# A change to a kernel

A Trainium2 kernel in Tile. Each change is traced through the code before it is run; then its result is given, and at the end why.

## The inputs

From the reference program:

~~~python
D_MODEL = 2048
BATCH = 1
SEQ = 256
DEPTH = 1
CHUNK = 64
SB_HEADS = 8
SB_HEAD_DIM = 128
SB_WIDTH = SB_HEADS * SB_HEAD_DIM
Q_BLOCK = 128
SGU_GROUPS = 8
SGU_GROUP_DIM = 128
SGU_WIDTH = SGU_GROUPS * SGU_GROUP_DIM
SGU_BLOCK = 128
N_BRANCHES = 2
IN_COLS = 3 * SB_WIDTH + 2 * SGU_WIDTH + N_BRANCHES * D_MODEL
N_GROUPS = 4
EXPERTS_PER_GROUP = 8
N_EXPERTS = N_GROUPS * EXPERTS_PER_GROUP
TOP_K_INNER = 2
D_EXPERT = 512
EXPERT_BLOCK = 128
LN_EPS = 1e-5
DEEPNORM_ALPHA = (2.0 * DEPTH) ** 0.25
DEEPNORM_BETA = (8.0 * DEPTH) ** -0.25
kernel_name = "chunk_causal_hybrid_sb_sgu_hmoe_deepnorm"
_drawn_inputs = setup_inputs
def setup_inputs(seed: int = 0) -> dict:
    key = jax.random.key(seed)
    ks = jax.random.split(key, 24)
    f32 = jnp.float32
    d = D_MODEL
    def nrm(k, shape, scale):
        return jax.random.normal(k, shape, f32) * scale
    return {
        "x": nrm(ks[0], (BATCH, SEQ, d), 1.0),
        "c": nrm(ks[1], (BATCH, d), 1.0),
        "w_ada": nrm(ks[2], (DEPTH, d, 6 * d), d ** -0.5),
        "b_ada": nrm(ks[3], (DEPTH, 6 * d), 0.01),
        "w_in": nrm(ks[4], (DEPTH, d, IN_COLS), d ** -0.5),
        "sgu_w": nrm(ks[5], (DEPTH, SGU_GROUPS, SGU_BLOCK, SGU_BLOCK), 0.5 * SGU_BLOCK ** -0.5),
        "sgu_b": 1.0 + nrm(ks[6], (DEPTH, SGU_GROUPS, SGU_BLOCK), 0.02),
        "sgu_ln_g": 1.0 + nrm(ks[7], (DEPTH, SGU_WIDTH), 0.02),
        "sgu_ln_b": nrm(ks[8], (DEPTH, SGU_WIDTH), 0.02),
        "w_proj_a": nrm(ks[9], (DEPTH, SB_WIDTH, d), SB_WIDTH ** -0.5),
        "w_proj_b": nrm(ks[10], (DEPTH, SGU_WIDTH, d), SGU_WIDTH ** -0.5),
        "w_out": nrm(ks[11], (DEPTH, d, d), DEEPNORM_BETA * d ** -0.5),
        "ln1_g": 1.0 + nrm(ks[12], (DEPTH, d), 0.02),
        "ln1_b": nrm(ks[13], (DEPTH, d), 0.02),
        "w_group": nrm(ks[14], (DEPTH, d, N_GROUPS), d ** -0.5),
        "b_group": nrm(ks[15], (DEPTH, N_GROUPS), 0.01),
        "w_router": nrm(ks[16], (DEPTH, d, N_EXPERTS), d ** -0.5),
        "b_router": nrm(ks[17], (DEPTH, N_EXPERTS), 0.01),
        "w_gate": nrm(ks[18], (DEPTH, N_EXPERTS, d, D_EXPERT), d ** -0.5),
        "w_up": nrm(ks[19], (DEPTH, N_EXPERTS, d, D_EXPERT), d ** -0.5),
        "w_down": nrm(ks[20], (DEPTH, N_EXPERTS, D_EXPERT, d), DEEPNORM_BETA * D_EXPERT ** -0.5),
        "ln2_g": 1.0 + nrm(ks[21], (DEPTH, d), 0.02),
        "ln2_b": nrm(ks[22], (DEPTH, d), 0.02),
    }
def setup_inputs(seed=0):
    import zlib
    import numpy as np
    out = dict(_drawn_inputs(seed))
    spreads = {}
    factors = {'b_ada': 4.654,
     'sgu_b': 8.0,
     'sgu_ln_g': 36.078,
     'sgu_ln_b': 36.112,
     'b_group': 64.0,
     'b_router': 19.984,
     'ln2_g': 7.489,
     'ln2_b': 7.803}
    for name, (base, spread) in spreads.items():
        noise = np.random.default_rng([zlib.crc32(name.encode()), seed]).standard_normal(out[name].shape)
        drawn = base * np.exp(spread * noise) if base else spread * noise
        out[name] = __import__('jax').numpy.asarray(drawn.astype(out[name].dtype))
    for name, factor in factors.items():
        out[name] = (out[name] * factor).astype(out[name].dtype)
    return out
~~~

## The kernel

This version passes the check below. Parts that the changes do not touch are left out, as marked.

~~~python
import math
from contextlib import ExitStack
import concourse.bass as bass
import concourse.tile as tile
from concourse import mybir
from concourse._compat import with_exitstack
F32 = mybir.dt.float32
F32R = mybir.dt.float32r
I32 = mybir.dt.int32
AF = mybir.ActivationFunctionType
ALU = mybir.AluOpType
AX = mybir.AxisListType
D = 2048
KT = 16
NT = 2
T = 256
H = 8
G = 8
NE = 32
EPS = 1e-5
ALPHA = 2.0 ** 0.25
FAR = 1000.0
NST = 4
NW = 6
NM8 = 8
NMORE = 2
ADA3 = (2, 1, 0, 0, 1, 1, 0, 1, 1, 1)
ADAM = (1, 1, 1, 1, 1, 1, 1, 1, 2, 1, 1, 1, 1, 1, 1, 1)
ADAO = (1, 1, 1, 1)
# ... lines 30 to 33 left out
HEADA = (1,) * 8
SLOTS = 512 + 64
WIDE = range(2, 26, 4)
@with_exitstack
def trunk_kernel(ctx, tc, x, c_t, w_ada1, w_ada2, b_ada, b_adac, w_in, sgu_wt, sgu_b, sgu_ln, w_pr, w_o, w_r, b_r,
                 w_gu, w_down, ln1_c, ln1_g, ln1_b, ln2_g, ln2_b, out):
    nc = tc.nc
    E = mybir.EngineType
    ctx.enter_context(tc.manual_schedule(engines={E.SP, E.Pool}))
    cp = ctx.enter_context(tc.tile_pool(name="consts", bufs=1))
    wk = ctx.enter_context(tc.tile_pool(name="work", bufs=1))
    ps = ctx.enter_context(tc.tile_pool(name="psum", bufs=1, space=bass.MemoryType.PSUM))
    V, S, P, TE = nc.vector, nc.scalar, nc.gpsimd, nc.tensor
    def m8(name, dt=F32):
        return wk.tile([128, D], dt, name=name, tag="m8", bufs=NM8)
    def w8(name, dt=F32):
        return wk.tile([128, D], dt, name=name, tag="w", bufs=NW)
    def k4(name, dt=F32):
        return wk.tile([128, 1024], dt, name=name, tag="k4", bufs=1)
    def k2(name, dt=F32):
        return wk.tile([128, 512], dt, name=name, tag="k2", bufs=4)
    def k1(name, dt=F32):
        return wk.tile([128, 256], dt, name=name, tag="k1", bufs=5)
    def pa(name):
        return ps.tile([128, 512], F32, name=name, tag="pa", bufs=4)
    def pb(name):
        return ps.tile([128, 512], F32, name=name, tag="pb", bufs=4)
    def blocks(t, n=4):
        return [t[:, 512 * i:512 * (i + 1)] for i in range(n)]
    def row_bcast(v):
        return bass.AP(tensor=v.tensor, offset=v.offset, ap=[[0, 128], [1, D]])
    ring = [cp.tile([128, D], F32, name=f"ring{i}") for i in range(NST)]
    at = [0]
    def chunk(src, cond=None):
        t = ring[at[0] % len(ring)]
        at[0] += 1
        dst = t if len(src.shape) == 2 else t.rearrange("p (a b) -> p a b", a=src.shape[1])
        if cond is None:
            nc.sync.dma_start(dst, src)
        else:
            nc.sync.dma_start(dst, src, cond=cond)
        return t
    nT = [m8(f"nT{i}") for i in range(2)]
    X = [m8(f"x{n}") for n in range(NT)]
    vt, sut, qT, kT_ = m8("vt"), m8("sut"), m8("qT"), m8("kT")
    l1c = sut[:, :2 * KT].rearrange("p (a k) -> p a k", a=2)
    cact = cp.tile([128, KT], F32, name="cact")
    S.dma_start(cact, c_t)
    S.dma_start(l1c, ln1_c)
    bcol = cp.tile([128, 6 * KT], F32, name="bcol")
    brc = cp.tile([36, 1], F32, name="brc")
    lnc = cp.tile([128, 2, G], F32, name="lnc")
    wr = cp.tile([128, KT, 39], F32, name="wr")
    ones = cp.tile([128, 128], F32, name="ones")
    V.memset(ones, 1.0)
    V.memset(wr[:, :, 38:39], 1.0)
    before = cp.tile([128, 128], F32, name="before")
    P.affine_select(before, ones, [[1, 128]], ALU.is_gt, 0.0, base=0, channel_multiplier=-1)
    notbefore = cp.tile([128, 128], F32, name="notbefore")
    V.tensor_scalar(notbefore, before, -1.0, 1.0, op0=ALU.mult, op1=ALU.add)
    ident = cp.tile([128, 128], F32, name="ident")
    P.affine_select(ident, ones, [[1, 128]], ALU.is_equal, 0.0, base=0, channel_multiplier=-1)
    quart = cp.tile([128, 1], F32, name="quart")
# ... lines 97 to 99 left out
    eps = cp.tile([128, 1], F32, name="eps")
    V.memset(eps, EPS)
    desc = cp.tile([128, 8], F32, name="desc")
    P.iota(desc, pattern=[[-1, 8]], base=8, channel_multiplier=0, allow_small_or_imprecise_dtypes=True)
    slotc = cp.tile([128, 11], F32, name="slotc")
# ... lines 105 to 113 left out
    place = cp.tile([32, NE], F32, name="place")
    V.memset(place[:, 0:1], NE - 1.0)
    for c0, c1, st, base, by in ((1, 2, 1, 6, 1), (2, 26, 4, 0, 1), (3, 27, 4, 7, 3), (4, 27, 4, 8, 3), (5, 27, 4, 9, 3),
                                 (26, 32, 1, 25, 1)):
        P.iota(place[:, c0:c1:st], pattern=[[by, (c1 - c0 + st - 1) // st]], base=base, channel_multiplier=0,
               allow_small_or_imprecise_dtypes=True)
    erow = cp.tile([32, NE], F32, name="erow")
    P.iota(erow, pattern=[[1, NE]], base=0, channel_multiplier=0, allow_small_or_imprecise_dtypes=True)
    ecol = cp.tile([32, 2], F32, name="ecol")
    P.iota(ecol, pattern=[[0, 2]], base=0, channel_multiplier=1, allow_small_or_imprecise_dtypes=True)
    V.memset(erow[:, 0:1], 1e6)
    V.memset(ecol[0:1, 1:2], 1e6)
    csg = cp.tile([128, KT], F32, name="csg")
    S.activation(csg, cact, AF.Silu)
    def stats(parts, name):
        st = wk.tile([128, 4, 6], F32, name=f"st_{name}", tag="st", bufs=4)
        for i, p in enumerate(parts):
            V.bn_stats(st[:, i], p)
        return moments(st, len(parts), name)
    def moments(st, n, name):
        mv = wk.tile([128, 4], F32, name=f"mv_{name}", tag="mv", bufs=4)
        V.bn_aggr(mv[:, 0:2], st[:, :n])
        S.activation(mv[:, 3:4], mv[:, 1:2], AF.Sqrt, bias=eps)
        V.reciprocal(mv[:, 2:3], mv[:, 3:4])
        return mv
    def norm_x():
        means = []
        for n in range(NT):
            mv = stats(blocks(X[n]), f"x{n}")
            V.tensor_scalar(X[n][:, :256], X[n][:, :256], mv[:, 0:1], mv[:, 2:3], op0=ALU.subtract, op1=ALU.mult)
            means.append(mv)
        for n in range(NT):
            mv = means[n]
            V.tensor_scalar(X[n][:, 256:], X[n][:, 256:], mv[:, 0:1], mv[:, 2:3], op0=ALU.subtract, op1=ALU.mult)
    def run_idle(to, n):
        for i in range(n):
            TE.matmul(to[:, :128], ones, ones, start=True, stop=True)
    def turn_x(kp):
        pt = pb(f"pt{kp}")
        for k in range(2):
            for n in range(NT):
                TE.transpose(pt[:, k * 256 + n * 128:k * 256 + (n + 1) * 128],
                             X[n][:, (2 * kp + k) * 128:(2 * kp + k + 1) * 128], ident)
        S.copy(nT[kp // 4][:, (kp % 4) * 512:(kp % 4 + 1) * 512], pt)
    def split(w):
        wh, wl = w8("wh", F32R), w8("wl", F32R)
        S.copy(wh, w)
        V.tensor_sub(wl, w, wh)
        return wh, wl
    def split_out(dh, dl, src):
        S.copy(dh, src)
        V.tensor_sub(dl, src, dh)
    def mm3(acc, lh, ll, rh, rl, first, last):
        TE.matmul(acc, lh, rh, start=first, stop=False)
        TE.matmul(acc, lh, rl, start=False, stop=False)
        TE.matmul(acc, ll, rh, start=False, stop=last)
    big = wk.tile([128, KT * SLOTS], F32R, name="hT", tag="big", bufs=1)
    hh, hl = big[:, :2 * D], big[:, 2 * D:4 * D]
    def hT(part, kt, c0=0, c1=256):
        return part[:, kt * 256 + c0:kt * 256 + c1]
    w_at = [0]
    early = []
    def in_chunk():
        i = w_at[0]
        w_at[0] += 1
        return split(early.pop(0) if early else chunk(w_in[i]))
    def row_part(accs, parts, kts, w, c0, first, last, begins=False):
        wh, wl = parts
        if begins:
# ... lines 183 to 188 left out
        for k, kt in enumerate(kts):
# ... lines 190 to 193 left out
    def col_part(accs, parts, kts, w, c0):
        wh, wl = parts
        for t in range(4):
            for k, kt in enumerate(kts):
                s = slice(k * w + c0 + t * 128, k * w + c0 + (t + 1) * 128)
                mm3(accs[t // 2][:, (t % 2) * 256:(t % 2 + 1) * 256], wh[:, s], wl[:, s], hT(hh, kt), hT(hl, kt),
                    k == 0, kt == kts[-1])
    def col_tile(name, parts=None):
        wh, wl = parts or in_chunk()
        acc = pa(name)[:, :256]
        for kt in range(KT):
            s = slice(kt * 128, (kt + 1) * 128)
            mm3(acc, wh[:, s], wl[:, s], hT(hh, kt), hT(hl, kt), kt == 0, kt == KT - 1)
        return acc
    cols = {n: cp.tile([128, KT], F32, name=n) for n in ("sh1", "sc1", "sh2", "sc2")}
    held = {}
    def ada_part(v, src, k0, wd, on_pe=False):
        on_pe = on_pe or v == 1
        pg = pb(f"pg{v}")
        comp = k2(f"comp{v}")[:, :wd]
        for i, a in enumerate(src):
            w = a if any(a is t for t in held.values()) else chunk(a)
            for k in range(D // wd):
                kt = D // wd * i + k
                col, ws = csg[:, kt:kt + 1], w[:, wd * k:wd * (k + 1)]
                if on_pe:
                    j = kt % 4
                    TE.matmul(pg[32 * j:32 * j + 32, :wd], col.to_broadcast([128, 32]), ws, start=kt < 4, stop=kt >= 12)
                elif kt == 0:
                    V.tensor_scalar(comp, ws, col, None, op0=ALU.mult)
# ... lines 224 to 228 left out
        if on_pe:
            S.copy(comp, pg[:, :wd])
        if held:
            yield
        if on_pe:
            pg = pb("pcols")
        for b in range(nb):
            TE.matmul(pg[:, b:b + 1], comp[:, b * 128:(b + 1) * 128], quart if on_pe else ones[:, 0:1],
                      start=True, stop=True)
        V.scalar_tensor_tensor(cols["sc1" if v == 1 else "sh1"][:, k0:k0 + nb], pg[:, 0:nb], float(v == 1),
                               bcol[:, v * KT + k0:v * KT + k0 + nb], op0=ALU.add, op1=ALU.add)
        yield
    def ada_half(f):
        for v in range(2):
            yield from ada_part(v, [w_ada1[v, 0, 2 * f + c] for c in range(2)], 2 * f, 256, True)
    def ada_stage(s):
        for v in range(2):
            yield from ada_part(v, [w_ada1[v, s, c] for c in range(4)], 4 * s, 512, s == 1)
    vtv = vt.rearrange("p (n c) -> p n c", n=NT)
    sva = [[pa(f"sv{g}{n}") for n in range(NT)] for g in range(2)]
    def park(dst, acc, first):
        if first:
            S.copy(dst, acc)
        else:
            V.tensor_add(dst, dst, acc)
    def in_stage(kts):
# ... lines 255 to 261 left out
        for kt in kts:
            t = nT[kt // 8][:, (kt % 8) * 256:(kt % 8 + 1) * 256]
            V.tensor_scalar(t, t, cols["sc1"][:, kt:kt + 1], cols["sh1"][:, kt:kt + 1], op0=ALU.mult, op1=ALU.add)
            split_out(hT(hh, kt), hT(hl, kt), t)
            if first and kt == 0:
                S.copy(wh[:, 1024:], w0[:, 1024:])
        V.tensor_sub(wl, w0, wh)
        coming, left = (wh, wl), 10 * 512 // w
        for dst in (None, sut, qT, kT_, vtv):
            for g in range(2):
                c0 = g * 512 % w
                if c0 == 0:
                    parts, left = coming, left - 1
                    coming = in_chunk() if left else None
                if dst is None:
                    row_part(sva[g], parts, kts, w, c0, first, last, first and g == 0)
                else:
                    accs = [pb(f"a{g}{n}") for n in range(2)]
                    if dst is vtv:
                        row_part(accs, parts, kts, w, c0, True, True)
                    else:
                        col_part(accs, parts, kts, w, c0)
                    for n in range(2):
                        park(dst[:, n, g * 512:(g + 1) * 512] if dst is vtv else
                             dst[:, (2 * g + n) * 512:(2 * g + n + 1) * 512], accs[n], first)
                yield
    gate1, gate2 = [None], [None]
    def ada_steps():
        for v in (2, 3, 4, 5):
# ... lines 291 to 294 left out
            for h in range(2):
                acc = k4(f"acc{v}")
                for a in range(8):
                    w = chunk(w_ada2[v - 2, h, a])
                    for k in range(2):
                        c, ws = csg[:, 2 * a + k:2 * a + k + 1], w[:, 1024 * k:1024 * (k + 1)]
                        if a == 0 and k == 0:
                            V.tensor_scalar(acc, ws, c, None, op0=ALU.mult)
                        else:
                            V.scalar_tensor_tensor(acc, ws, c, acc, op0=ALU.mult, op1=ALU.add)
                    yield
                pg = pb(f"pg{v}")
                if v in (2, 5):
                    for i in range(2):
                        j = 2 * h + i
                        TE.matmul(pg[32 * j:32 * j + 32, :], ones[:, :32], acc[:, 512 * i:512 * (i + 1)],
                                  start=True, stop=True)
                    V.tensor_add(comp[64 * h:64 * h + 64], comp[64 * h:64 * h + 64], pg[64 * h:64 * h + 64])
                    if h == 1:
                        (gate1 if v == 2 else gate2)[0] = comp
                else:
                    for b in range(8):
                        TE.matmul(pg[:, b:b + 1], acc[:, 128 * b:128 * (b + 1)], ones[:, 0:1], start=True, stop=True)
                    V.scalar_tensor_tensor(cols["sh2" if v == 3 else "sc2"][:, 8 * h:8 * h + 8], pg[:, 0:8],
                                           float(v == 4), bcol[:, v * KT + 8 * h:v * KT + 8 * h + 8],
                                           op0=ALU.add, op1=ALU.add)
                yield
    ada_it = ada_steps()
    def ada_step(n=1):
        for _ in range(n):
            next(ada_it, None)
    def grow(extra):
        nonlocal ring
        r = at[0] % len(ring)
        ring = ring[r:] + ring[:r] + extra
        at[0] = 0
    def shrink(gone):
        nonlocal ring
        r = at[0] % len(ring)
        ring = [t for t in ring[r:] + ring[:r] if not any(t is g for g in gone)]
        at[0] = 0
    def pull(n):
        for _ in range(n):
            next(ahead, None)
    nc.sync.dma_start(X[0], x[:128])
    nc.sync.dma_start(X[1], x[128:])
    held = {(v, c): chunk(w_ada1[v, 0, c]) for v, c in ((0, 0), (1, 0), (0, 1), (1, 1))}
# ... lines 342 to 349 left out
    run_idle(pb("idle"), 34)
    shift, scale = [ada_part(v, [held[v, c] for c in range(2)], 0, 256, True) for v in range(2)]
    turn_x(0)
    kst, lsum, gb = bcol[:, 32:37], bcol[:, 37:42], bcol[:, 80:96]
# ... lines 354 to 357 left out
    next(shift)
    next(scale)
    plsum = pb("plsum")
    TE.matmul(plsum[:, 0:3], ones, lsum[:, 0:3], start=True, stop=True)
# ... lines 362 to 368 left out
    next(shift)
    next(scale)
    next(shift)
    next(scale)
    TE.matmul(plsum[:, 4:6], ones, lsum[:, 3:5], start=True, stop=True)
    V.tensor_scalar(kst[:, 3:5], plsum[:, 4:6], 1.0 / D, None, op0=ALU.mult)
# ... lines 375 to 380 left out
    next(shift)
    next(scale)
    held.clear()
    turn_x(4)
# ... lines 385 to 387 left out
    nc.sync.dma_start(brc, b_r)
    more = [m8(f"ringa{i}") for i in range(NMORE)]
    grow(more)
    for kts, ahead, pace in (((0, 1), ada_half(1), PACE0), ((2, 3), ada_stage(1), PACE2),
                             (range(4, 8), ada_stage(2), PACE1), (range(8, 12), ada_stage(3), PACE3)):
        for i, _ in enumerate(in_stage(kts)):
            pull(pace[i])
            if kts[0] == 0 and i < 3:
                turn_x(5 + i)
        begin.close()
    shrink(more)
    sgu = m8("sgu")
    wst = sgu[:, :1024].rearrange("p (g t) -> p g t", g=G)
    bsg = sgu[:, 1024:].rearrange("p (g t) -> p g t", g=G)
# ... lines 402 to 405 left out
    def more_in(n):
        for i in range(n):
            next(last)
            ada_step(ADA3[n_in[0]])
            n_in[0] += 1
    more_in(4)
    V.memset(wst[64:128, :, 0:64], 0.0)
    for i in range(2):
        prs = pb(f"prs{i}")
        TE.matmul(prs, ones, sgu[:, i * 512:(i + 1) * 512], start=True, stop=True)
        for g in range(4 * i, 4 * i + 4):
            V.scalar_tensor_tensor(bsg[:, g], prs[:, (g - 4 * i) * 128:(g - 4 * i + 1) * 128], lnc[:, 1, g:g + 1],
                                   bsg[:, g], op0=ALU.mult, op1=ALU.add)
    sv = m8("sv")
    svv = sv.rearrange("p (n c) -> p n c", n=NT)
    for n in range(NT):
# ... lines 422 to 428 left out
    more_in(4)
    obh, obl = m8("obh", F32R), m8("obl", F32R)
    for g in range(G):
        pm = pb("pm")[:, :256]
# ... lines 433 to 440 left out
    more_in(2)
    oah, oal = m8("oah", F32R), m8("oal", F32R)
    qscale = 128.0 ** -0.5
    scr = m8("scr")
    tall = [[scr[:, 768 * (b % 2) + 384 * i:768 * (b % 2) + 384 * (i + 1)] for i in range(2)] for b in range(4)]
    for b in range(4):
        tall[b] += [t[:, 512 * b:512 * b + 384] for t in (qT, kT_)]
    def head_z(b):
        for i in range(2):
            h = 2 * b + i
            q, k = qT[:, h * 256:(h + 1) * 256], kT_[:, h * 256:(h + 1) * 256]
            z[i] = pb("z")[:, :384]
            TE.matmul(z[i][:, :256], k[:, :128], q, start=True, stop=True)
            TE.matmul(z[i][:, 256:], k[:, 128:], q[:, 128:], start=True, stop=True)
    def head_exp(b):
        for i in range(2):
            S.activation(tall[b][i], z[i], AF.Copy, scale=qscale)
            S.activation(tall[b][2 + i], z[i], AF.Abs, scale=qscale)
        for i in range(2):
            S.activation(tall[b][2 + i], tall[b][2 + i], AF.Exp, scale=-1.0)
    def head_ln(b):
        for i in range(2):
            zs, r = tall[b][i], tall[b][2 + i]
            S.activation(r, r, AF.Ln, bias=1.0)
            V.scalar_tensor_tensor(r, zs, 0.0, r, op0=ALU.max, op1=ALU.add)
            diag = r.rearrange("p (b t) -> p b t", b=3)[:, 0:3:2]
            V.tensor_mul(diag, diag, before[:, None, :].to_broadcast([128, 2, 128]))
    def head_sum(b):
        for i in range(2):
            zs, sp = tall[b][i], tall[b][2 + i]
            cs = pb("cs")[:, :384]
            TE.matmul(cs[:, :256], notbefore, sp[:, :256], start=True, stop=False, skip_group_check=True)
            TE.matmul(cs[:, 128:256], ones, sp[:, 256:], start=False, stop=True, skip_group_check=True)
            TE.matmul(cs[:, 256:], notbefore, sp[:, 256:], start=True, stop=True, skip_group_check=True)
            V.tensor_sub(zs, zs, cs)
            dg = zs.rearrange("p (b t) -> p b t", b=3)[:, 0:3:2]
            V.scalar_tensor_tensor(dg, notbefore[:, None, :].to_broadcast([128, 2, 128]), -1e30, dg, op0=ALU.mult,
                                   op1=ALU.add)
    def head_weights(b):
        for i in range(2):
            S.activation(tall[b][i], tall[b][i], AF.Exp)
    def head_out(b):
        for i in range(2):
            h, w = 2 * b + i, tall[b][i]
            o = pb("o")[:, :256]
            TE.matmul(o, vtv[:, 0, h * 128:(h + 1) * 128], w[:, :256], start=True, stop=False, skip_group_check=True)
            TE.matmul(o[:, 128:], vtv[:, 1, h * 128:(h + 1) * 128], w[:, 256:], start=False, stop=True,
                      skip_group_check=True)
            split_out(oah[:, h * 256:(h + 1) * 256], oal[:, h * 256:(h + 1) * 256], o)
# ... lines 490 to 517 left out
    heads.close()
    mh = [m8(f"mh{i}", F32R) for i in range(2)]
    ml = [m8(f"ml{i}", F32R) for i in range(2)]
    def mT(part, kt, c0=0, c1=256):
        return part[kt // 8][:, (kt % 8) * 256 + c0:(kt % 8) * 256 + c1]
    for i in range(KT):
# ... lines 524 to 532 left out
        for b, (oh, ol, sg) in enumerate(((oah, oal, sa), (obh, obl, sb))):
            acc = pa(f"pr{i}{b}")[:, :256]
            for k in range(8):
                s = slice((b * 8 + k) * 128, (b * 8 + k + 1) * 128)
                t = slice(k * 256, (k + 1) * 256)
                mm3(acc, wh[:, s], wl[:, s], oh[:, t], ol[:, t], k == 0, k == 7)
            V.tensor_mul(sg, sg, acc)
# ... lines 540 to 542 left out
    big = wk.tile([128, KT * SLOTS], F32, name="tl", tag="big", bufs=1)
    t_ = [big[:, n * D:(n + 1) * D] for n in range(NT)]
    l1g, l1b = big[:, 2 * D:3 * D], big[:, 3 * D:4 * D]
    for n in range(NT):
        S.dma_start(t_[n], x[n * 128:(n + 1) * 128])
    S.dma_start(l1g, row_bcast(ln1_g))
    S.dma_start(l1b, row_bcast(ln1_b))
    g1 = m8("g1")
    def gate1_rows(j):
        pe = pb("pe")
        TE.matmul(pe, ident[32 * j:32 * j + 32, 32 * j:32 * j + 1].to_broadcast([32, 128]),
                  gate1[0][32 * j:32 * j + 32, :], start=True, stop=True)
        S.copy(g1[:, j * 512:(j + 1) * 512], pe)
    dummy = cp.tile([128, 1], F32, name="dummy")
    st1 = [wk.tile([128, 4, 6], F32, name=f"st_t{n}", tag="st", bufs=4) for n in range(NT)]
    s4 = bcol[:, 58:66].rearrange("p (n g) -> p n g", n=NT)
    mvt = bcol[:, 86:94].rearrange("p (n a) -> p n a", n=NT)
    def residual(g, n, acc):
        s = slice(g * 512, (g + 1) * 512)
        V.tensor_mul(acc, acc, g1[:, s])
        V.scalar_tensor_tensor(t_[n][:, s], t_[n][:, s], ALPHA, acc, op0=ALU.mult, op1=ALU.add)
        V.bn_stats(st1[n][:, g], t_[n][:, s])
    def gained(g, n):
        s = slice(g * 512, (g + 1) * 512)
        tg = k2("tg") if g < 3 else last_g[:, 512 * n:512 * (n + 1)]
        V.tensor_mul(tg, t_[n][:, s], l1g[:, s])
        S.activation(tg, tg, AF.Square, scale=D ** -0.5, accum_out=s4[:, n, g:g + 1])
    plT = pb("plT")[:39, :256]
    def turn(kp):
        pt = pb(f"ptr{kp}")
        for k in range(2):
            for n in range(NT):
                TE.transpose(pt[:, k * 256 + n * 128:k * 256 + (n + 1) * 128],
                             t_[n][:, (2 * kp + k) * 128:(2 * kp + k + 1) * 128], ident)
        tT = k2("tT")
        S.copy(tT, pt)
        return tT
    def route(kp, tT):
        for k in range(2):
            kt = 2 * kp + k
            TE.matmul(plT, wr[:, kt], tT[:, k * 256:(k + 1) * 256], start=kt == 0, stop=kt == KT - 1)
    c4 = cp.tile([36, 4], F32, name="c4")
    rowc = cp.tile([128, 4, 36], F32, name="rowc")
    def fold_shift():
        pr0 = pb("pr0")
        for kt in range(KT):
            TE.matmul(pr0[:36, 0:1], wr[:, kt, :36], cols["sh2"][:, kt:kt + 1], start=kt == 0, stop=kt == KT - 1)
        V.tensor_add(c4[:, 3:4], pr0[:36, 0:1], brc)
        V.tensor_mul(wr[:, :, :36], wr[:, :, :36], cols["sc2"][:, :, None].to_broadcast([128, KT, 36]))
    def fold_scale():
        pr1 = pb("pr1")
        for kt in range(KT):
            TE.matmul(pr1[:36, 0:3], wr[:, kt, :36], wr[:, kt, 36:39], start=kt == 0, stop=kt == KT - 1)
        V.tensor_copy(c4[:, 0:3], pr1[:36, 0:3])
        V.tensor_mul(wr[:, :, :36], wr[:, :, :36], wr[:, :, 37:38].to_broadcast([128, KT, 36]))
        V.tensor_scalar(wr[:, :, 38], gb, 2.0 / D, None, op0=ALU.mult)
        V.tensor_scalar(wr[:, :, 36], wr[:, :, 37], 1.0 / D, None, op0=ALU.mult)
        V.scalar_tensor_tensor(wr[:, :, 37], wr[:, :, 37], -2.0 / D, wr[:, :, 37], op0=ALU.mult, op1=ALU.mult)
    def fold_rows():
        prc = pb("prc")
        for i in range(4):
            TE.transpose(prc[:, i * 64:i * 64 + 36], c4[:, i:i + 1].to_broadcast([36, 128]), ident[:36, :36])
        V.tensor_copy(rowc, prc[:, :256].rearrange("p (i e) -> p i e", i=4)[:, :, :36])
    for g in range(4):
        accs = [pa(f"y{g}{n}") for n in range(NT)]
        for q in range(4):
            wh, wl = split(chunk(w_o[g * 4 + q]))
            for n in range(NT):
                for k in range(4):
                    kt = 4 * q + k
                    s = slice(k * 512, (k + 1) * 512)
                    mm3(accs[n], mT(mh, kt, n * 128, n * 128 + 128), mT(ml, kt, n * 128, n * 128 + 128),
                        wh[:, s], wl[:, s], kt == 0, kt == KT - 1)
            ada_step(ADAO[g])
            if q == 2:
                gate1_rows(g)
            if g < 2 and q in (1, 3):
                (fold_shift, int, fold_scale, fold_rows)[2 * g + q // 2]()
        if g < 3:
# ... lines 622 to 624 left out
        if g == 2:
            S.activation(dummy, st1[1][:, 2, 0:1], AF.Sqrt, bias=eps, scale=0.0)
        if g > 0:
            for kp in (2 * g - 2, 2 * g - 1):
                route(kp, turn(kp))
    ctx.enter_context(tc.manual_schedule(engines={E.PE, E.Activation, E.DVE}))
    xa = [w8(f"xa{n}") for n in range(NT)]
    nh = [m8(f"nh{n}", F32R) for n in range(NT)]
    nl = [m8(f"nl{n}", F32R) for n in range(NT)]
    nst = at[0] % NST
    ring = ring[nst:] + ring[:nst]
    ring += [w8(f"ringw{i}") for i in range(4)] + [m8(f"ringm{i}") for i in range(4)]
    at[0] = 0
    def sources(e):
        return [w_gu[e, c] for c in range(8)] + [w_down[e, j * 128:(j + 1) * 128] for j in range(4)]
    def load(src, cond=None, new=()):
        t = [chunk(a, None if c in new else cond) for c, a in enumerate(src)]
        return t[:8], t[8:]
    def some(i):
        return nc.sync.value_load(cnt[:1, CS + i:CS + i + 1], min_val=0, max_val=T) > 0
    def load_place(i):
        e = nc.sync.value_load(cnt[:1, ES + i:ES + i + 1], min_val=0, max_val=NE - 1)
        return load([a.rearrange("a p c -> (a p) c") for a in sources(bass.ds(e, 1))], some(i), (8, 9) if i == 1 else ())
    w0 = sources(0)
    first_weights = load(w0[7::-1] + w0[8:])
    first_weights = first_weights[0][::-1], first_weights[1]
    rows = bcol[:, 78:86].rearrange("p (a n) -> p a n", a=4)
    nm2, r2, nb, mr = rows[:, 0], rows[:, 1], rows[:, 2], rows[:, 3]
    mt, rt1 = mvt[:, :, 0], mvt[:, :, 2]
    def moments_t(n):
        V.bn_aggr(mvt[:, n, 0:2], st1[n])
        S.activation(mvt[:, n, 3:4], mvt[:, n, 1:2], AF.Sqrt, bias=eps)
    def norm(b, n):
        s = slice(512 * b, 512 * (b + 1))
        V.scalar_tensor_tensor(xa[n][:, s], t_[n][:, s], mt[:, n:n + 1], l1g[:, s], op0=ALU.subtract, op1=ALU.mult)
        V.scalar_tensor_tensor(xa[n][:, s], xa[n][:, s], rt1[:, n:n + 1], l1b[:, s], op0=ALU.mult, op1=ALU.add)
    def normed(b, n):
        s = slice(512 * b, 512 * (b + 1))
        for dst in (nh[n], t_[n]):
            S.activation(dst[:, s], xa[n][:, s], AF.Identity, bias=nb[:, n:n + 1], scale=r2[:, n:n + 1])
    def second():
        s1, s2, s3 = [pl[:, :128].rearrange("p (n e) -> p n e", n=NT)[:, :, 36 + i] for i in range(3)]
# ... lines 667 to 670 left out
        V.tensor_reduce(s4s, s4, axis=AX.X, op=ALU.add)
# ... lines 672 to 680 left out
        V.tensor_scalar(a, a, kst[:, 4:5], 0.0, op0=ALU.add, op1=ALU.max)
        S.activation(w, a, AF.Sqrt, bias=eps)
    def part(n):
        V.scalar_tensor_tensor(tmp[:, n], rowc[:, 1], mr[:, n:n + 1], rowc[:, 0], op0=ALU.mult, op1=ALU.add)
    def logits(n):
        V.scalar_tensor_tensor(tmp[:, n], rowc[:, 2], nm2[:, n:n + 1], tmp[:, n], op0=ALU.mult, op1=ALU.add)
        V.scalar_tensor_tensor(lg[:, n], pl[:, n * 64:n * 64 + 36], rt1[:, n:n + 1], tmp[:, n], op0=ALU.mult, op1=ALU.add)
    def rt(shape, name):
        return wk.tile([128] + shape, F32, name=name, tag=name)
# ... lines 690 to 715 left out
    P.iota(ioslot, pattern=[[1, 512]], base=0, channel_multiplier=0, allow_small_or_imprecise_dtypes=True)
# ... lines 717 to 729 left out
    def first_max(vals, w, name):
        m = rt([NT, 1], name + "m")
        V.tensor_reduce(m, vals, axis=AX.X, op=ALU.max)
        oh = rt([NT, w], name + "o")
        V.tensor_tensor(oh, vals, m.to_broadcast([128, NT, w]), op=ALU.is_equal)
        V.tensor_mul(oh, oh, desc[:, None, :w].to_broadcast([128, NT, w]))
        f = rt([NT, 1], name + "f")
        V.tensor_reduce(f, oh, axis=AX.X, op=ALU.max)
        V.tensor_tensor(oh, oh, f.to_broadcast([128, NT, w]), op=ALU.is_equal)
        return m, oh
    gl = lg[:, :, 0:4]
    gm, go = first_max(gl, 4, "g")
    gob = go[:, :, :, None].to_broadcast([128, NT, 4, 8])
    el = rw[:, 0].rearrange("p n (g e) -> p n g e", g=4)
    V.tensor_mul(el, lg[:, :, 4:36].rearrange("p n (g e) -> p n g e", g=4), gob)
    ig = rt([NT, 8], "ig")
    V.tensor_reduce(ig, el.rearrange("p n g e -> p n e g"), axis=AX.X, op=ALU.add)
    m1, o1 = first_max(ig, 8, "e1")
    ig2 = rt([NT, 8], "ig2")
# ... lines 749 to 760 left out
    pk = pb("pk")
    TE.matmul(pk[:, :96], before, eh.rearrange("p a e -> p (a e)"), start=True, stop=False, skip_group_check=True)
    TE.matmul(pk[:, 32:64], ones, eh[:, 0], start=False, stop=False, skip_group_check=True)
    TE.matmul(pk[:, :96], cntT, before[:NE, None, :NE].to_broadcast([NE, 3, NE]), start=False, stop=True,
              skip_group_check=True)
    for n in range(NT):
# ... lines 767 to 769 left out
    V.tensor_tensor(ge, gl, gm.to_broadcast([128, NT, 4]), op=ALU.subtract)
    S.activation(ge, ge, AF.Exp)
    w2 = rt([NT, 1], "w2")
    V.tensor_sub(w2, m2, m1)
    S.activation(w2, w2, AF.Exp)
    def low(i):
        for n in range(NT):
            s = slice(512 * i, 512 * (i + 1))
            V.tensor_sub(nl[n][:, s], t_[n][:, s], nh[n][:, s])
    low(3)
    pos = pk[:, :64].rearrange("p (n e) -> p n e", n=NT)
    for k in range(2):
        V.tensor_mul(pp[:, k], ee[:, k], pos)
    p2 = rt([2, NT], "p2")
    V.tensor_reduce(p2, pp, axis=AX.X, op=ALU.add)
    hot = k4("hot", F32R)
    for n in range(NT):
        ht = k2("ht")
        V.tensor_scalar(ht, ioslot, p2[:, 0, n:n + 1], None, op0=ALU.is_equal)
        V.scalar_tensor_tensor(hot[:, n * 512:(n + 1) * 512], ioslot, p2[:, 1, n:n + 1], ht, op0=ALU.is_equal,
                               op1=ALU.add)
    cnt = cp.tile([128, 5 * NE + 8], I32, name="cnt")
    CS, FS, ES, LS, AS, VM, WS = 0, NE, 2 * NE, 3 * NE, 4 * NE, 5 * NE, 5 * NE + 2
    first = rt([NE], "first")
    V.tensor_copy(first, pk[:, 64:96])
    kr, kc = bcol[:32, :NE], bcol[:32, NE:NE + 4]
    srt = notbefore[:32].rearrange("p (a e) -> p a e", a=4)
    V.scalar_tensor_tensor(kr, pk[:NE, 96:128], float(NE), erow, op0=ALU.mult, op1=ALU.subtract)
    V.scalar_tensor_tensor(kc[:, 0:1], cntT[:, 0:1], float(NE), ecol[:, 1:2], op0=ALU.mult, op1=ALU.subtract)
    V.tensor_tensor(srt[:, 0], pk[:NE, 64:96], ident[:NE, :NE], op=ALU.mult)
    V.tensor_scalar(kr, kr, kc[:, 0:1], None, op0=ALU.is_gt)
    V.tensor_reduce(kc[:, 2:3], srt[:, 0], axis=AX.X, op=ALU.add)
    V.tensor_reduce(kc[:, 1:2], kr, axis=AX.X, op=ALU.add)
    for j, v in ((1, kc[:, 2:3]), (0, cntT[:, 0:1]), (2, ecol[:, 0:1])):
        V.tensor_scalar(srt[:, j], place, kc[:, 1:2], v, op0=ALU.is_equal, op1=ALU.mult)
    V.tensor_scalar(srt[:, 3], place, kc[:, 1:2], None, op0=ALU.is_equal)
    def by_place():
        psrt = pb("psrt")
        TE.matmul(psrt[:, :96], ones[:NE], srt[:, 0:3].rearrange("p a e -> p (a e)"), start=True, stop=True)
        V.tensor_copy(cnt[:, :3 * NE], psrt[:, :96])
        V.tensor_scalar(cnt[:, WS:WS + 6], psrt[:, NE + 2:NE + 26:4], 32.0, 512.0, op0=ALU.add, op1=ALU.min)
    xs = big.rearrange("p (k s) -> p k s", k=KT)
    def left_over():
        lv = pp[:, 0]
        V.tensor_scalar(lv[:, 0], cnt[:, CS:CS + NE], 32.0, None, op0=ALU.is_gt)
        V.memset(lv[:, 0, 2:26:4], 0.0)
        V.tensor_scalar(lv[:, 1], cnt[:, CS:CS + NE], 96.0, None, op0=ALU.is_gt)
        V.tensor_copy(cnt[:, LS:LS + NE], lv[:, 0])
        V.tensor_add(lv[:, 1], lv[:, 1], lv[:, 0])
        V.tensor_copy(cnt[:, AS:AS + NE], lv[:, 1])
        V.tensor_reduce(lv[:, 0, 1:2], lv[:, 1], axis=AX.X, op=ALU.max)
        V.tensor_tensor(lv[:, 0, 0:1], lv[:, 0, 1:2], cnt[:, CS + 28:CS + 29], op=ALU.max)
        V.tensor_copy(cnt[:, VM:VM + 2], lv[:, 0, 0:2])
    def gather(kt):
        pg = pb("pgat")
        s = slice(kt * 128, (kt + 1) * 128)
        for n in range(NT):
            TE.matmul(pg, nh[n][:, s], hot[:, n * 512:(n + 1) * 512], start=n == 0, stop=False)
            TE.matmul(pg, nl[n][:, s], hot[:, n * 512:(n + 1) * 512], start=False, stop=n == NT - 1)
        if kt % 2:
            V.tensor_scalar(xs[:, kt, :512], pg, cols["sc2"][:, kt:kt + 1], cols["sh2"][:, kt:kt + 1], op0=ALU.mult,
                            op1=ALU.add)
        else:
            S.activation(xs[:, kt, :512], pg, AF.Identity, bias=cols["sh2"][:, kt:kt + 1],
                         scale=cols["sc2"][:, kt:kt + 1])
    rwe = k2("rwe")
    rwT = k2("rwT")
    def weights():
        pg_ = rt([NT, 1], "pgrp")
        V.tensor_reduce(pg_, ge, axis=AX.X, op=ALU.add)
        V.reciprocal(pg_, pg_)
        w1 = rt([NT, 1], "w1")
        V.tensor_scalar(w1, w2, 1.0, None, op0=ALU.add)
        V.reciprocal(w1, w1)
        V.tensor_mul(w1, w1, pg_)
        V.tensor_mul(w2, w2, w1)
        V.tensor_mul(pp[:, 0], ee[:, 0], w1.to_broadcast([128, NT, NE]))
        V.tensor_mul(pp[:, 1], ee[:, 1], w2.to_broadcast([128, NT, NE]))
        V.tensor_add(rw[:, 1], pp[:, 0], pp[:, 1])
        far = rt([NT, NE], "far")
        V.tensor_scalar(far, eh[:, 0:2], -FAR, FAR, op0=ALU.mult, op1=ALU.add)
        V.tensor_tensor(far, far, first[:, None, :].to_broadcast([128, NT, NE]), op=ALU.subtract)
        V.tensor_tensor(rw[:, 0], pos, far, op=ALU.add)
    def weights_turned():
        prt = pb("prt")
        for a in range(2):
            for n in range(NT):
                TE.transpose(prt[:32, a * 256 + n * 128:a * 256 + (n + 1) * 128], rw[:, a, n], ident)
        V.tensor_copy(rwe[:32], prt[:32, :])
        pro = pb("pro")
        TE.matmul(pro[:32], srt[:, 3], rwe[:32], start=True, stop=True)
        V.tensor_copy(rwT[:32], pro[:32, :])
    misc, y4 = m8("misc"), m8("y4")
    g64 = misc[:, :1024].rearrange("p (b c) -> p b c", b=2)
    xnb = [misc[:, 1024 + 512 * i:1536 + 512 * i].rearrange("p (k s) -> p k s", k=KT) for i in range(2)]
    ring[8:8] = [m8(f"ringl{i}") for i in range(2)]
    at[0] = 0
    def gate2_halves():
        for b in range(2):
            for h in range(2):
                j = 2 * b + h
                for r in range(2):
                    S.copy(g64[64 * h + 32 * r:64 * h + 32 * r + 32, b], gate2[0][32 * j:32 * j + 32, :])
    xw = k4("xw").rearrange("p (k s) -> p k s", k=KT)
    def slot_rows(psl, col, sl=None):
        sl = k1("sl") if sl is None else sl
        V.tensor_scalar(sl, psl[:, :256], slotc[:, col:col + 1], None, op0=ALU.is_equal)
        V.tensor_mul(sl, sl, psl[:, 256:])
        return sl
    def expert(gu, dn, narrow=None, wide=None, order=range(8), before_c=None, in_chain=None, own=None):
        def gate_up(acc, tiles, x, c, k, i):
            w = gu[c].rearrange("p (k a f) -> p k a f", k=2, a=2)[:, k]
            m = 128 // tiles
            f = 512 // tiles
            for j in range(tiles):
                TE.matmul(acc[m * j:m * j + m, :2 * f].rearrange("p (a f) -> p a f", a=2), x[:, 2 * c + k],
                          w[:, :, f * j:f * (j + 1)], start=i + k == 0, stop=i + k == 8)
        def hidden(acc, w):
            sg, hb, hbT = [own[0][:, 256 * i:256 * (i + 1)] for i in range(3)] if own else \
                (k1("sg"), k1("hb"), k1("hbT"))
            S.activation(sg[:, :w], acc[:, :w], AF.Silu)
            V.tensor_mul(hb[:, :w], sg[:, :w], acc[:, w:2 * w])
            return hb, hbT
        def turned(hb, hbT, w):
            pt = pa("ptr")
            for i in range(w // 128):
                TE.transpose(pt[:, i * 128:(i + 1) * 128], hb[:, i * 128:(i + 1) * 128], ident)
            S.copy(hbT[:, :w], pt[:, :w])
            return hbT
        pn = narrow and pa("pgun")
        pw = wide and pa("pguw")
        for i, c in enumerate(order):
            if before_c:
                before_c(i)
            for k in range(2):
                if narrow:
                    gate_up(pn, 4, narrow[0], c, k, i)
            for k in range(2):
                if wide:
                    gate_up(pw, 2, xw, c, k, i)
        hn = narrow and hidden(pn, 128)
        hw = wide and hidden(pw, 256)
        extra = in_chain and in_chain()
        if wide:
            psl = wide[0]()
        hn = narrow and turned(*hn, 128)
        hw = wide and turned(*hw, 256)
        if wide:
            sl = [slot_rows(psl, wide[1] + h, own and own[0][:, 1024 + 256 * h:1280 + 256 * h]) for h in range(2)]
        pdn = narrow and pa("pdn")
        pdw = wide and [pb(f"pdw{b}") for b in range(2)]
        for j in range(4):
            for n in range(4):
                d = dn[j][:, 512 * n:512 * (n + 1)]
                if narrow:
                    TE.matmul(pdn[32 * n:32 * n + 32, :], hn[:, 32 * j:32 * j + 32], d, start=j == 0, stop=j == 3)
            for n in range(4):
                d = dn[j][:, 512 * n:512 * (n + 1)]
                if wide:
                    l = hw[:, (j % 2) * 128 + 64 * (j // 2):(j % 2) * 128 + 64 * (j // 2) + 64]
                    TE.matmul(pdw[n // 2][64 * (n % 2):64 * (n % 2) + 64, :], l, d, start=j == 0, stop=j == 3)
        if wide:
            ys = []
            for b in range(2):
                y = own[1][:, 512 * b:512 * (b + 1)] if own else k2("yw")
                V.tensor_mul(y, pdw[b], g64[:, b])
                ys.append(y)
            for n in range(NT):
                for j in range(4):
                    po = pb("po")
                    TE.matmul(po, sl[j % 2][:, n * 128:(n + 1) * 128], ys[j // 2], start=True, stop=True)
                    s = xa[n][:, 512 * j:512 * (j + 1)]
                    V.tensor_add(s, s, po)
        if narrow:
            el = narrow[1]
            if el is None:
                yl = k2("yl")
                V.tensor_mul(yl, pdn, gate2[0])
                return extra, yl
            for n in range(4):
                V.tensor_mul(y4[32 * el:32 * el + 32, 512 * n:512 * (n + 1)], pdn[32 * n:32 * n + 32, :],
                             gate2[0][32 * n:32 * n + 32, :])
        return extra
    def sel_rows(lhs):
        psl = pb("psl")
        TE.matmul(psl, lhs, rwT[:32], start=True, stop=True)
        return psl
    def rows0(c):
        if c == 0:
            norm(2, 0)
            normed(2, 0)
            gather(15)
            norm(2, 1)
            normed(2, 1)
            by_place()
            gather(14)
            low(2)
        if c in (0, 1):
            for n in range(NT):
                norm(1 - c, n)
                normed(1 - c, n)
        if c in (1, 2):
            low(2 - c)
        if c == 2:
            for n in range(NT):
                S.activation(xa[n], xa[n], AF.Copy, scale=ALPHA)
        if c == 3:
            P.memset(xs[:, :, 512:], 0.0)
            P.memset(y4, 0.0)
        if c < 7:
            gather(13 - 2 * c)
            gather(12 - 2 * c)
        if c == 2:
            weights()
        if c == 5:
            weights_turned()
        if c == 6:
            left_over()
    def leftovers():
        r, own = ring, (y4, misc[:, 1024:])
        with tc.For_i(0, NE, 1) as i:
            va = nc.values_load(cnt[:1, bass.ds(i + AS, 1)], min_val=0, max_val=2)
            with tc.If(va > 0):
                es = nc.sync.value_load(cnt[:1, bass.ds(i + ES, 1)], min_val=0, max_val=NE - 1)
                for t, src in zip(r, sources(bass.ds(es, 1))):
                    nc.sync.dma_start(t, src.rearrange("a p c -> (a p) c"))
                ev = nc.vector.value_load(cnt[:1, bass.ds(i + ES, 1)], min_val=0, max_val=NE - 1)
                rc = wk.tile([128, 2, NT], F32, name="rc", tag="rc")
                V.tensor_copy(rc, rw[:, :, :, bass.ds(ev, 1)].rearrange("p a n e -> p a (n e)"))
                def rows():
                    psl = pb("pslf")
                    for n in range(NT):
                        for a in range(2):
                            TE.transpose(psl[:, a * 256 + n * 128:a * 256 + (n + 1) * 128],
                                         rc[:, a, n:n + 1].to_broadcast([128, 128]), ident)
                    return psl
                def rest(j):
                    off = 32 + 64 * j
                    f = nc.vector.value_load(cnt[:1, bass.ds(i + FS, 1)], min_val=0, max_val=512 - off - 1)
                    V.tensor_copy(xw, xs[:, :, bass.ds(f + off, 64)])
                    expert(r[:8], r[8:], None, (rows, 1 + 2 * j), own=own)
                vl = nc.values_load(cnt[:1, bass.ds(i + LS, 1)], min_val=0, max_val=1)
                with tc.If(vl > 0):
                    rest(0)
                vc = nc.values_load(cnt[:1, bass.ds(i + CS, 1)], min_val=0, max_val=T)
                with tc.If(vc > 96):
                    rest(1)
                    with tc.If(vc > 160):
                        rest(2)
                        with tc.If(vc > 224):
                            rest(3)
        for n in range(NT):
            for b in range(4):
                s = xa[n][:, 512 * b:512 * (b + 1)]
                V.tensor_reduce(s12[:, 0, n, b:b + 1], s, axis=AX.X, op=ALU.add)
                squares(n, b, s, pb("sq"))
    expert(*first_weights, (xs[:, :, :32], 0), order=range(7, -1, -1), before_c=rows0)
    gate2_halves()
    s12 = bcol[:, 40:56].rearrange("p (a n b) -> p a n b", a=2, n=NT)
    nsh = bcol[:, 56:58]
    V.tensor_scalar(nsh, nm2, ALPHA, None, op0=ALU.mult)
    def squares(n, b, s, to):
        S.activation(to, s, AF.Square, bias=nsh[:, n:n + 1], accum_out=s12[:, 1, n, b:b + 1])
    def add_four(sl, y=None, rows=128):
        for n in range(NT):
            for b in range(4):
                po = pb("po")
                s = xa[n][:, 512 * b:512 * (b + 1)]
                if y is None:
                    TE.matmul(po, sl[:rows, n * 128:(n + 1) * 128], y4[:rows, 512 * b:512 * (b + 1)], start=True,
                              stop=True)
                else:
                    r = slice(32 * b, 32 * b + 32)
                    TE.matmul(po, sl[r, n * 128:(n + 1) * 128], y[r], start=True, stop=True)
                V.scalar_tensor_tensor(s, po, 1.0, s, op0=ALU.mult, op1=ALU.add, accum_out=s12[:, 0, n, b:b + 1])
                squares(n, b, s, po)
    def at_place(i, in_chain=None, alone=False):
        gu, dn = load_place(i)
        f = nc.gpsimd.value_load(cnt[:1, FS + i:FS + i + 1], min_val=0, max_val=512)
        P.tensor_copy(xnb[i % 2], xs[:, :, bass.ds(f, 32)])
        wide = None
        if i in WIDE:
            f = nc.gpsimd.value_load(cnt[:1, WS + i // 4:WS + i // 4 + 1], min_val=32, max_val=512)
            P.tensor_copy(xw, xs[:, :, bass.ds(f, 64)])
            wide = lambda: sel_rows(ident[:32, i:i + 1].to_broadcast([32, 128])), 1
        return expert(gu, dn, (xnb[i % 2], None if alone else i % 4), wide, in_chain=in_chain)
    def group(q):
        def sel_four():
            t = k1("selt")[:32, :128]
            V.tensor_copy(t.rearrange("p (e s) -> p e s", s=32), ident[:32, 4 * q:4 * q + 4, None].to_broadcast([32, 4, 32]))
            return sel_rows(t)
        for i in range(max(1, 4 * q), 4 * q + 3):
            psl = at_place(i, sel_four if i == 26 else None)
        if q == 6:
            add_four(slot_rows(psl, 0), rows=96)
            tc.mark_branch_hint_location("rare", hint="LikelyTaken", engines=(E.PE, E.Activation, E.DVE))
            sl, yl = at_place(27, lambda: slot_rows(sel_rows(ident[:32, 27:28].to_broadcast([32, 128])), 0), alone=True)
            S.activation(dummy, eps, AF.Sqrt)
            add_four(sl, yl)
# ... lines 1069 to 1073 left out
    def moments_2():
        V.tensor_reduce(m12, s12, axis=AX.X, op=ALU.add)
        V.scalar_tensor_tensor(mv[:, 1], m12[:, 0], 1.0 / D, nsh, op0=ALU.mult, op1=ALU.add)
        V.tensor_scalar(mv[:, 0], m12[:, 0], 1.0 / D, None, op0=ALU.mult)
        V.tensor_mul(mv[:, 1], mv[:, 1], mv[:, 1])
        V.scalar_tensor_tensor(mv[:, 2], m12[:, 1], 1.0 / D, mv[:, 1], op0=ALU.mult, op1=ALU.subtract)
        S.activation(mv[:, 3], mv[:, 2], AF.Sqrt, bias=eps)
        V.reciprocal(mv[:, 3], mv[:, 3])
    l2 = []
    def load_l2():
        nonlocal ring
        for v in (ln2_g, ln2_b):
            l2.append(chunk(row_bcast(v)))
        r = at[0] % len(ring)
        ring = ring[r:] + ring[:r - 2]
        at[0] = 0
    for q in range(5):
# ... lines 1091 to 1108 left out
    for n in range(NT):
        for b in range(4):
            t = xa[n][:, 512 * b:512 * (b + 1)]
            V.scalar_tensor_tensor(t, t, mv[:, 0, n:n + 1], l2g[b], op0=ALU.subtract, op1=ALU.mult)
            V.scalar_tensor_tensor(t, t, mv[:, 3, n:n + 1], l2b[b], op0=ALU.mult, op1=ALU.add)
            if b % 2 or n and b > 1:
                c0 = 512 * b if n and b > 1 else 512 * b - 512
                (nc.sync if b % 2 else nc.scalar).dma_start(out[n * 128:(n + 1) * 128, c0:512 * (b + 1)],
                                                            xa[n][:, c0:512 * (b + 1)])
def _lay(i):
    import numpy as np
    def a(name):
        return np.asarray(i[name])
    w = a("w_in")[0]
    def turned(c0, n):
        return w[:, c0:c0 + n * 128].reshape(16, 128, n, 128).transpose(2, 1, 0, 3).reshape(n, 128, 2048)
    def rows(m, c0, n):
        return m[:, c0:c0 + n * 512].reshape(4, 4, 128, n, 512).transpose(3, 0, 2, 1, 4).reshape(n * 4, 128, 2048)
# ... lines 1127 to 1151 left out
def kernel(**inputs):
    import concourse.bacc as _bacc
    from concourse.bass_utils import run_bass_kernel_spmd as _run
    nc = _bacc.Bacc("TRN2", target_bir_lowering=False, num_devices=1)
    arrays = {f"in_{n}": v for n, v in _lay(inputs).items()}
    args = [nc.dram_tensor(n, v.shape, mybir.dt.from_np(v.dtype), kind="ExternalInput").ap()
            for n, v in arrays.items()]
    args.append(nc.dram_tensor("out_0", (256, 2048), F32, kind="ExternalOutput").ap())
    with tile.TileContext(nc) as tc:
        trunk_kernel(tc, *args)
    r = _run(nc, [arrays], core_ids=[0])
    return r.results[0]["out_0"].reshape(1, 256, 2048)
~~~

## The check

Each version is built for the chip and then run in the instruction-level simulator with its race detector on. The run must end, and the outputs must be finite and agree with the reference within bounds. A version can fail by a data race, a semaphore race, a deadlock, NaN or inf, wrong values, a read of memory that it has not written, or a refusal by the build. The simulator fills memory that was never written with NaN and refuses most reads of bytes that still belong to an earlier tile. Tile gives a tile its slot at its first write; tiles of one tag take their slots in the order in which the code first writes them, while other ready work may be reordered; a deadlock over slots is found when the kernel is built.

## Change 1, to the kernel above

~~~diff
--- before.py
+++ after.py
@@ -809,6 +809,7 @@
         V.tensor_copy(cnt[:, :3 * NE], psrt[:, :96])
         V.tensor_scalar(cnt[:, WS:WS + 6], psrt[:, NE + 2:NE + 26:4], 32.0, 512.0, op0=ALU.add, op1=ALU.min)
     xs = big.rearrange("p (k s) -> p k s", k=KT)
+    x0 = big[:, KT * (SLOTS - 32):].rearrange("p (k s) -> p k s", k=KT)
     def left_over():
         lv = pp[:, 0]
         V.tensor_scalar(lv[:, 0], cnt[:, CS:CS + NE], 32.0, None, op0=ALU.is_gt)
@@ -820,6 +821,13 @@
         V.tensor_reduce(lv[:, 0, 1:2], lv[:, 1], axis=AX.X, op=ALU.max)
         V.tensor_tensor(lv[:, 0, 0:1], lv[:, 0, 1:2], cnt[:, CS + 28:CS + 29], op=ALU.max)
         V.tensor_copy(cnt[:, VM:VM + 2], lv[:, 0, 0:2])
+    def gather_0(kt):
+        pg = pb("pgat0")[:, :32]
+        s = slice(kt * 128, (kt + 1) * 128)
+        for n in range(NT):
+            TE.matmul(pg, nh[n][:, s], hot[:, n * 512:n * 512 + 32], start=n == 0, stop=False)
+            TE.matmul(pg, nl[n][:, s], hot[:, n * 512:n * 512 + 32], start=False, stop=n == NT - 1)
+        S.activation(x0[:, kt], pg, AF.Identity, bias=cols["sh2"][:, kt:kt + 1], scale=cols["sc2"][:, kt:kt + 1])
     def gather(kt):
         pg = pb("pgat")
         s = slice(kt * 128, (kt + 1) * 128)
@@ -958,11 +966,11 @@
         if c == 0:
             norm(2, 0)
             normed(2, 0)
-            gather(15)
+            gather_0(15)
             norm(2, 1)
             normed(2, 1)
             by_place()
-            gather(14)
+            gather_0(14)
             low(2)
         if c in (0, 1):
             for n in range(NT):
@@ -970,15 +978,11 @@
                 normed(1 - c, n)
         if c in (1, 2):
             low(2 - c)
-        if c == 2:
-            for n in range(NT):
-                S.activation(xa[n], xa[n], AF.Copy, scale=ALPHA)
         if c == 3:
-            P.memset(xs[:, :, 512:], 0.0)
             P.memset(y4, 0.0)
         if c < 7:
-            gather(13 - 2 * c)
-            gather(12 - 2 * c)
+            gather_0(13 - 2 * c)
+            gather_0(12 - 2 * c)
         if c == 2:
             weights()
         if c == 5:
@@ -1023,7 +1027,15 @@
                 s = xa[n][:, 512 * b:512 * (b + 1)]
                 V.tensor_reduce(s12[:, 0, n, b:b + 1], s, axis=AX.X, op=ALU.add)
                 squares(n, b, s, pb("sq"))
-    expert(*first_weights, (xs[:, :, :32], 0), order=range(7, -1, -1), before_c=rows0)
+    def some_rows():
+        for kt in range(4):
+            gather(kt)
+    expert(*first_weights, (x0, 0), order=range(7, -1, -1), before_c=rows0, in_chain=some_rows)
+    for kt in range(4, KT):
+        gather(kt)
+    P.memset(xs[:, :, 512:], 0.0)
+    for n in range(NT):
+        S.activation(xa[n], xa[n], AF.Copy, scale=ALPHA)
     gate2_halves()
     s12 = bcol[:, 40:56].rearrange("p (a n b) -> p a n b", a=2, n=NT)
     nsh = bcol[:, 56:58]
~~~

### Trace

1. The diff, in order.
 - New view `x0`: the last 512 fp32 columns of `big`, read as `[128, 16, 32]`.
 - New `gather_0(kt)`: four matmuls of 32 columns into a `pb` tile, then an ACT write of `x0[:, kt]`.
 - `rows0` calls `gather_0` for all 16 `kt`. It loses the ALPHA scaling of `xa` and the memset of `xs[:, :, 512:]`, and keeps `P.memset(y4, 0.0)` at c == 3.
 - New `some_rows`: `gather(0..3)` as expert 0's `in_chain`. Expert 0 now takes `x0`.
 - After expert 0 come `gather(4..15)`, the `xs` memset and the ALPHA scaling.

2. Extent of `x0`. KT*(SLOTS-32) = 16*544 = 8704 and 16*576 = 9216, so it covers columns 8704..9216, 512 in all = 16*32. The older contents of `big` are `t_[0]` 0..2048, `t_[1]` 2048..4096, `l1g` 4096..6144 and `l1b` 6144..8192. Does a `gather_0` write land on live data? No: 8704 is above 8192.

3. Does `x0` collide with `xs`? `xs[:, 15]` is 8640..9216, so `gather(15)` writes 8640..9152 over `x0` rows kt 0..13, and the memset covers 9152..9216, `x0` rows 14 and 15. Both follow expert 0's `gate_up` reads in the code, inside the same tile, so the dependency is tracked. `gather(14)` ends at 8576. Closed.

4. Is `x0` written before each read? At i = 0, c is 7, kt 14 and 15; `rows0(0)` has written 15, 14, 13, 12. At i = 3, c is 4, kt 8 and 9; `rows0(2)` wrote 9 and 8. At i = 7, c is 0, kt 0 and 1; `rows0(6)` wrote both. Every row is present.

5. Are the `nh`/`nl` pieces ready? kt 12..15 need block 3: `low(3)` is done earlier. kt 8..11 need block 2: `low(2)` is in `rows0(0)`, used from `rows0(1)`. kt 4..7 need block 1: `low(1)` at c == 1, used at c == 3. kt 0..3 need block 0: `low(0)` at c == 2, used at c == 5. Closed.

6. Do `gather(0..3)` overwrite `t_` too early? They write columns 0..2240, which hold `t_[0]` and the start of `t_[1]`. The last printed reader is `low(0)` at c == 2, ahead of `in_chain`. Moving the ALPHA copy is also harmless here: `xa` is read by `normed` up to c == 1, and `add_four` comes later.

7. Operand legality. `gather_0` uses the F32R operands of `gather` with a narrower moving operand, writes 32 fp32 columns of one PSUM bank, and ACT reads PSUM and writes SBUF. `x[:, 2*c+k]` is a contiguous `[128, 32]` stationary. Closed.

8. The slots of tag `m8` (`NM8 = 8`). `gather` now runs later, so `nh` and `nl` live longer. Who holds m8 during expert 0? `nh` takes 2, `nl` 2, and `ringm0..3` 4: eight. `first_weights` writes 12 chunks over a ring of 4 + 4 + 4 tiles, so all four `ringm` tiles are written, and they stay in `ring` for later experts and `leftovers`. `g1`, `mh` and `ml` had to be released for these eight to fit. No ninth slot exists.

9. Who needs a ninth? `y4 = m8("y4")` is first written by `P.memset(y4, 0.0)` at c == 3. It can take a slot only when one of `nh0`, `nh1`, `nl0`, `nl1` is released. Every call of `gather` reads all four:
 `TE.matmul(pg, nh[n][:, s], hot[...])` and `TE.matmul(pg, nl[n][:, s], hot[...])` for n in 0, 1.
 Their last reader used to be `gather(0)` at c == 6, before expert 0 finished its gate and up products. Pool merely stood still until then. Now the last reader is `gather(15)`, after expert 0.

10. Does anything before `gather(15)` need `y4`? Expert 0 has `narrow = (x0, 0)`, so `el` is 0 and not None, and the end of `expert` runs four times
 `V.tensor_mul(y4[32 * el:32 * el + 32, ...], pdn[...], gate2[0][...])`.
 These DVE writes follow the Pool memset of the same tile, and they precede `gather(4)` in the code.

11. Could DVE go past them? `ctx.enter_context(tc.manual_schedule(engines={E.PE, E.Activation, E.DVE}))` is in force, so the three engines keep the written order; the Trainium skill's PSUM page also calls the VectorE queue strict FIFO. Hence the DVE evacuation of `gather(5)` (`if kt % 2: V.tensor_scalar(xs[:, kt, :512], pg, ...)`) waits behind the four `y4` products.

12. Could PE reach `gather(15)` without DVE? `pb` has four bufs. `gather(4)`, 6, 8 and 10 are emptied by ACT. `gather(5)`, 7, 9 and 11 each keep a `pb` slot until DVE empties it, and with those four held `gather(12)` has no slot. In strict rotation the stop comes even sooner. Either way PE never issues `gather(15)`.

13. The cycle: the `y4` memset needs an m8 slot; the slot needs `gather(15)`'s matmuls; those need a `pb` slot; that needs the DVE evacuation of `gather(5)`; that stands behind `y4`'s product; that needs the `y4` memset. Could `misc` or `ringl` release something? No, they are later claimants of the same tag. The moved `xs` memset follows the `y4` memset on Pool, so it is stuck as well but is not needed for the cycle.

14. Weighing. Addresses, write-before-read and operands all close. The slot cycle rests on printed lines, holds on every schedule that keeps the written engine order, and would be found while the kernel is built, before any value is computed. The forecast is a deadlock over the m8 slot of `y4`.

Verdict before the run: it deadlocks (chance of passing: 4 in 100).

### Result

The version deadlocked.

~~~text
DeadlockException: Deadlock detected!
Tile y4_6651 (needed by I-6777, InstMemset from kernel.py::982) is waiting for a slot of tag 'm8' of pool 'work' (bufs=8); all of that tag's slots are held by nh0_6425, nh1_6426, nl0_6427, nl1_6428, ringm0_6433, ringm1_6434, ringm2_6435, ringm3_6436.
Tile pgat_6985 (needed by I-6986, InstMatmult from kernel.py::835) is waiting for a slot of tag 'pb' of pool 'psum' (bufs=4); all of that tag's slots are held by pgat_6943, pgat_6955, pgat_6967, pgat_6979.
If the tiles on a line above must be live at the same time, raise bufs= for their tag or give some of them another tag.
  line 1172, in kernel: with tile.TileContext(nc) as tc:
~~~

## Trying a fix

Steps 9 to 13 found it. `y4_6651` is step 9's claimant, `nh0_6425` to `ringm3_6436` step 8's eight holders. The four held `pgat` tiles, 12 numbers apart, are step 12's odd gathers; `pgat_6985` is `gather(12)`. Repair: put every `gather` before expert 0's `y4` products.

~~~diff
--- before.py
+++ after.py
@@ -1029,9 +1029,7 @@
                 squares(n, b, s, pb("sq"))
     def some_rows():
-        for kt in range(4):
+        for kt in range(KT):
             gather(kt)
     expert(*first_weights, (x0, 0), order=range(7, -1, -1), before_c=rows0, in_chain=some_rows)
-    for kt in range(4, KT):
-        gather(kt)
     P.memset(xs[:, :, 512:], 0.0)
     for n in range(NT):
~~~

All 16 gathers now stand after expert 0's gate and up products and before its `y4` products, so no evacuation waits on `y4`. `gather(15)` then frees four m8 slots, exactly enough for `y4`, `misc`, `ringl0` and `ringl1`. `gather(15)` overwrites `x0` only after `gate_up` has read it, and the last printed `t_`, `l1g` and `l1b` reads come earlier. The left-out lines and never-computed values remain the risk; passing is likely. Chance of passing: 88 in 100.

The patched version passed the check.

The run confirms that with all 16 gathers ahead of the `y4` products the build and the simulated check pass; the patched version was not run on a chip. The patch cures the cycle and keeps `x0` and the late gathers. It gives up having `gather(4)` to `gather(15)` follow expert 0's down products. The code suggests another place to mend: the `y4` products themselves could be moved behind the gathers.

## Why change 1 failed

The rule that decides the case stands under the check: a tile gets its slot at its first write, so `P.memset(y4, 0.0)` waits for a release in `m8`, and DVE keeps its written order under `manual_schedule`. In the kernel before the change, `gather(0)` at c == 6 ended the printed use of `nh` and `nl` before DVE reached the `y4` products.

On a chip. The build stops while the instructions are being ordered, so no program exists and nothing reaches a chip.

The trace in hindsight. Steps 9 to 13 decided it and hold. The run settles the doubt in step 12 about "strict rotation": the held tiles are every second `pgat`, so freed slots were reused out of rotation and the stop came at the later point. The patched version keeps `x0` and gathers the full rows after expert 0's gate and up products, and its pass agrees with steps 2 to 7.

To carry over. When reads of a tile are moved later, check whether a tile of the same tag waits for that slot, and whether the moved reads, or any work that they wait for through another slot, sit behind the waiting tile's users on an engine that keeps its order.
